# A change to a kernel

A Trainium2 kernel in raw Bass. Each change is traced through the code before it is run; then its result is given, and at the end why.

## The inputs

From the reference program:

~~~python
D_MODEL = 1024
BATCH = 1
SEQ = 512
DEPTH = 2
N_META = 16
NORM_EPS = 1e-6
SSM_D_INNER = 2 * D_MODEL
SSM_HEAD_DIM = 64
SSM_HEADS = SSM_D_INNER // SSM_HEAD_DIM
SSM_GROUPS = 4
SSM_HEADS_PER_GROUP = SSM_HEADS // SSM_GROUPS
SSM_STATE = 128
SSM_CONV = 4
SSM_CHUNK = 256
SSM_CONV_DIM = SSM_D_INNER + 2 * SSM_GROUPS * SSM_STATE
SSM_IN_DIM = SSM_D_INNER + SSM_CONV_DIM + SSM_HEADS
SB_HEAD_DIM = 64
SB_HEADS = D_MODEL // SB_HEAD_DIM
SB_WIDTH = SB_HEADS * SB_HEAD_DIM
SB_Q_BLOCK = 128
D_FF = 256 * ((8 * D_MODEL // 3 + 255) // 256)
FFN_CONV = 3
CHUNK = 64
LEFT_CHUNKS = 8
BAND = LEFT_CHUNKS + 1
ATTN_HEAD_DIM = 64
ATTN_HEADS = D_MODEL // ATTN_HEAD_DIM
MAX_REL = 256
DN_HEAD_DIM = 128
DN_HEADS = D_MODEL // DN_HEAD_DIM
DN_WIDTH = DN_HEADS * DN_HEAD_DIM
CONV_K = 4
D_FF_2 = 4 * D_MODEL
EPS = 1e-6
N_MIXERS = 2
N_ATTN_LAYERS = (DEPTH + 1) // 2
N_DN_LAYERS = DEPTH // 2
_drawn_inputs = setup_inputs
def setup_inputs(seed=0):
    out = dict(first_inputs(seed))
    for name, value in second_inputs(seed + 1).items():
        if name != "x":
            out[name + "_2"] = value
    return out
def setup_inputs(seed=0):
    import zlib
    import numpy as np
    out = dict(_drawn_inputs(seed))
    spreads = {}
    factors = {'kv_norm': 4.79,
     'sb_norm': 8.0,
     'ffn_norm': 2.884,
     'ffn_conv_b': 2.796,
     'attn_norm_2': 8.0,
     'attn_rel_bias_2': 4.111,
     'dn_norm_2': 3.619,
     'dn_head_norm_2': 6.276,
     'mlp_norm_2': 3.118,
     'final_norm_2': 2.872}
    for name, (base, spread) in spreads.items():
        noise = np.random.default_rng([zlib.crc32(name.encode()), seed]).standard_normal(out[name].shape)
        drawn = base * np.exp(spread * noise) if base else spread * noise
        out[name] = jnp.asarray(drawn.astype(out[name].dtype))
    for name, factor in factors.items():
        out[name] = (out[name] * factor).astype(out[name].dtype)
    return out
~~~

## The kernel

This version passes the check below. Parts that the changes do not touch are left out, as marked.

~~~python
from contextlib import ExitStack
import concourse.bass as bass
from concourse import mybir
F32 = mybir.dt.float32
F32R = mybir.dt.float32r
ACT = mybir.ActivationFunctionType
ALU = mybir.AluOpType
AX = mybir.AxisListType.X
P = 128
D = 1024
KT = D // P
META = 16
SEQ = 512
# ... lines 14 to 40 left out
N_CONST = 11 * P + LA
# ... lines 42 to 73 left out
def build_program(nc, slabs, params, x_in, rel_in, consts_in, out):
    ctx = ExitStack()
    with ctx:
        sems = {}
        def S(name):
            if name not in sems:
                sems[name] = ctx.enter_context(nc.semaphore(name))
            return sems[name]
        cursor = [(nc.sbuf_base + 63) // 64 * 64]
        def place(name, shape, dt=F32, at=None):
# ... lines 84 to 86 left out
            if at is None:
                at = cursor[0]
                cursor[0] += (size + 31) // 32 * 32
            return nc.alloc_sbuf_tensor_at(name, shape, dt, offset=at), at
        def sb(name, *shape, dt=F32, at=None):
            return place(name, [P, *shape], dt, at)[0]
# ... lines 93 to 102 left out
        B, B0 = place("mix_b", [P, 5, D])
# ... lines 104 to 112 left out
        sqb, SQB_AT = place("sqb", [P, LA])
# ... lines 114 to 117 left out
        ident = cst[:, 0:P]
# ... lines 119 to 122 left out
        ones = cst[:, 11 * P:N_CONST]
        pad, PAD_AT = place("conv_in", [P, 2, 3 + LA])
# ... lines 125 to 129 left out
        ps = ctx.enter_context(nc.psum_tensor("ps", [P, 8, 512], F32))
        def scratch(prefix, start, size):
            at = [start]
# ... lines 133 to 141 left out
        def col(name, k=0, rows=slice(0, P)):
            return par[rows, PARAM_AT[name] + k:PARAM_AT[name] + k + 1]
# ... lines 144 to 157 left out
        def slab_hi(act, s, i=0):
            n = s + AHEAD
            act.wait_ge(S(f"w_loaded{n % RING}"), 16 * (n // RING + 1) + 16 * i)
            act.activation(w_high[:, n % RING, :], w_raw[:, n % RING, :], ACT.Copy).then_inc(S("w_hi"), 1)
        def slab_lo(dve, s, i=0):
            n = s + AHEAD
            dve.wait_ge(S("w_hi"), n + 1 + 4 * i)
            dve.tensor_tensor(w_low[:, n % RING, :], w_raw[:, n % RING, :],
                              w_high[:, n % RING, :].bitcast(F32), ALU.subtract).then_inc(S("w_lo"), 1)
# ... lines 167 to 216 left out
        def blocks_pe(pe, s, bank, hi, lo, b0, b1, k0, start, stop, T=LA):
# ... lines 218 to 254 left out
        def conv_taps(dve, name, j, i, width, wcol, conv0, T, skip=0):
# ... lines 256 to 259 left out
            for k in range(1, width):
                dve.wait_ge(S("conv"), conv0 + width * j + k + width * 4 * i)
                dve.scalar_tensor_tensor(acc, src[:, off + k:off + k + T], wcol(k), acc,
                                         ALU.mult, ALU.add).then_inc(S("conv"), 1)
# ... lines 264 to 272 left out
        def split_lo(dve, xi, kt, gain, T, gk=0):
            dve.wait_ge(S("x_hi"), KT * xi + kt + 1)
            dve.scalar_tensor_tensor(xl[:, kt, 0:T], hv(kt, T), gain_col(gain, gk + kt),
                                     xh[:, kt, 0:T].bitcast(F32), ALU.mult, ALU.subtract).then_inc(S("x_lo"), 1)
        def residual_dve(dve, name, T, split=None, join=False):
            s0, kgs = SLAB0[name], KGS[name]
            for u in range(KT):
# ... lines 280 to 284 left out
                dve.tensor_tensor(cut(hv(u, T), T), ps_tile((TILE0[name] + u) % 2, T), cut(hv(u, T), T),
                                  ALU.add).then_inc(S("tile_taken"), 1)
# ... lines 287 to 294 left out
        def join_square(act, u):
# ... lines 296 to 298 left out
            act.activation(dst, hv(u, SEQ), ACT.Square, scale=col("final_norm", u)).then_inc(S("join_sq"), 1)
        def join_add(dve, u):
# ... lines 301 to 303 left out
            dve.tensor_tensor(t1[:, 0, 0:SEQ], t1[:, 0, 0:SEQ], cacc[:, u % 2, 0:SEQ], ALU.add).then_inc(S("join_sum"), 1)
        def residual_act(act, name, T, n=None, split=None, join=False, first=0):
            s0, kgs = SLAB0[name], KGS[name]
            for u in range(KT):
# ... lines 308 to 317 left out
                elif n == 9:
# ... lines 319 to 324 left out
                    act.activation(hv(u, T), hv(u, T), ACT.Copy, scale=col("final_norm_2", u)).then_inc(S("y_gain"), 1)
# ... lines 326 to 334 left out
        def stats_pool(pool, n, T):
            for kt in range(1, KT if n < 9 else KT - 1):
# ... lines 337 to 339 left out
                pool.tensor_tensor(sqa[:, 0:T], sqa[:, 0:T], square_of(kt)[:, 0:T], ALU.add).then_inc(S("sumsq"), 1)
# ... lines 341 to 350 left out
        def stats_act(act, n, T):
# ... lines 352 to 357 left out
            act.activation(rstd[:, 0:T], rvar[:, 0:T], ACT.Exp, scale=-0.5).then_inc(S("rstd_ready"), 1)
# ... lines 359 to 370 left out
        def ffn_dve(dve, layer, n, split):
# ... lines 372 to 375 left out
            for r, k in enumerate(FFN_ROUNDS):
# ... lines 377 to 380 left out
                def hid_lo(q, i):
                    dve.wait_ge(S("mid_hi"), mid0 + q + 1 + 2 * i)
                    dve.tensor_tensor(tile_of(ml, q + 2 * i, TD), t1[:, q, 0:TD], tile_of(mh, q + 2 * i, TD).bitcast(F32),
                                      ALU.subtract).then_inc(S("mid_lo"), 1)
                def body(j, i):
# ... lines 386 to 393 left out
                    if j % 2:
                        dve.wait_ge(S("conv"), conv0 + 3 * (j + 1) + 12 * i)
                        dve.wait_ge(S("gate"), g0 + q + 1 + 2 * i)
                        dve.scalar_tensor_tensor(t1[:, q, 0:TD], cacc[:, 1, 0:TD], rcol("ffn_conv_b", tile, 4 * i),
                                                 t2[:, q, 0:TD], ALU.add, ALU.mult).then_inc(S("hidden"), 1)
# ... lines 399 to 405 left out
        def ffn_act(act, layer, n, n_next, split):
# ... lines 407 to 410 left out
            for r, k in enumerate(FFN_ROUNDS):
# ... lines 412 to 416 left out
                def body(j, i):
# ... lines 418 to 424 left out
                    else:
                        act.wait_ge(S("hidden"), g0 + q + 1 + 2 * i)
                        act.activation(tile_of(mh, q + 2 * i, TD), t1[:, q, 0:TD], ACT.Copy).then_inc(S("mid_hi"), 1)
# ... lines 428 to 435 left out
        def mlp_dve(dve, layer, n, split):
            stats_dve(dve, n)
            for r in range(MT // KT):
                name = f"mlp{layer}_up{r}"
                mid0, u0 = MID0[f"mlp{layer}"] + KT * r, 32 * layer + KT * r
                def hid_lo(j, i):
                    dve.wait_ge(S("mid_hi"), mid0 + j + 1 + 4 * i)
                    dve.wait_ge(S("squared"), u0 + j + 1 + 4 * i)
                    dve.tensor_tensor(ml[:, bass.ds(j + 4 * i, 1), 0:SEQ].rearrange("p a t -> p (a t)"),
                                      t2[:, j % 2, 0:SEQ],
                                      mh[:, bass.ds(j + 4 * i, 1), 0:SEQ].rearrange("p a t -> p (a t)").bitcast(F32),
                                      ALU.subtract).then_inc(S("mid_lo"), 1)
# ... lines 448 to 472 left out
        def softplus_act(act, sem, base, x, bias, e, l):
            act.activation(e, x, ACT.Abs, bias=bias).then_inc(sem, 1)
            act.wait_ge(sem, base + 1)
            act.activation(e, e, ACT.Exp, scale=-1.0).then_inc(sem, 1)
            act.wait_ge(sem, base + 2)
            act.activation(l, e, ACT.Ln, bias=1.0).then_inc(sem, 1)
        def softplus_dve(dve, sem, base, act_sem, act_val, x, bias, e, l, u, m, dst, first=1, last=9):
            def step(k, op):
                op.then_inc(sem, 1)
                dve.wait_ge(sem, base + k)
            if first == 1:
                dve.wait_ge(act_sem, act_val)
                step(1, dve.tensor_scalar(u, e, 1.0, -1.0, ALU.add, ALU.add))
                step(2, dve.tensor_scalar(m, u, 0.0, None, ALU.is_equal))
                step(3, dve.tensor_tensor(u, u, m, ALU.add))
                step(4, dve.tensor_tensor(l, l, m, ALU.add))
            if first <= 5 <= last:
                step(5, dve.reciprocal(u, u))
            if last == 9:
                step(6, dve.tensor_tensor(l, l, e, ALU.mult))
                step(7, dve.tensor_tensor(l, l, u, ALU.mult))
                step(8, dve.tensor_scalar(m, x, bias, 0.0, ALU.add, ALU.max))
                step(9, dve.tensor_tensor(dst, m, l, ALU.add))
# ... lines 496 to 519 left out
        def vtok_pe(pe, src, T, sem, base, first, bank=4):
# ... lines 521 to 530 left out
        def vtok_dve(dve, dst, T, first, bank=4):
# ... lines 532 to 697 left out
        def ssd_act(act):
# ... lines 699 to 727 left out
            def group_factor(g, b0):
# ... lines 729 to 735 left out
                act.activation(rstd[:], rvar[:], ACT.Exp, scale=-0.5).then_inc(S("ssd_grs"), 1)
            def group_hi(g, f):
                t = 4 * g + f
                act.wait_ge(S("hg_full"), t + 1)
                act.activation(hg_hi[:, t, :], X[:, t, :], ACT.Copy).then_inc(S("hg_hi"), 1)
            for j in range(XT):
                if j:
                    slab_hi(act, Z0 + j)
                if j == 2:
                    act.preload_act_table_set("natural_log_exp_and_others")
                    softplus_act(act, sem, 0, dt_in[R2, :], col("ssd_dt_bias", 0, R2), row_e, row_l)
                    act.activation(nega[R2, :], col("ssd_a_log", 0, R2), ACT.Exp).then_inc(sem, 1)
                    for rows, k in ((R32, 0), (R_LO, SSM_HEADS), (R_NONE, 0)):
                        act.activation(pick_r[rows, :], ident[rows, k:k + SSM_HEADS], ACT.Copy)
                    act.activation(sel_r[:], ident, ACT.Copy).then_inc(S("ssd_split"), 1)
                if j == 7:
                    act.wait_ge(S("ssd_scan"), 1)
                    act.activation(a_two[R2, 0:LA], a_rows[R2, :], ACT.Copy)
                    act.activation(a_two[R2, LA:LA + META], a_rows[R2, SEQ:LA], ACT.Copy).then_inc(S("ssd_split"), 1)
# ... lines 755 to 784 left out
        def ssd_dve(dve):
# ... lines 786 to 796 left out
            def step_size(first, last):
                softplus_dve(dve, sem, 0, S("ssd_softplus"), 3, dt_in[R2, :], col("ssd_dt_bias", 0, R2), row_e, row_l,
                             row_u, row_m, dt_rows[R2, :], first, last)
            def decay_rows():
# ... lines 801 to 810 left out
                dve.tensor_scalar(later_r[:], causal, 1.0, BIG, ALU.subtract, ALU.mult).then_inc(S("ssd_split"), 1)
            def tokens():
                dve.wait_ge(S("ssd_split"), 3)
                dve.tensor_tensor(a_two[R_LO, 0:LA], a_rows[R_LO, :], a_two[R_LO, 0:LA].bitcast(F32), ALU.subtract)
                dve.tensor_tensor(a_two[R_LO, LA:LA + META], a_rows[R_LO, SEQ:LA], a_two[R_LO, LA:LA + META].bitcast(F32),
                                  ALU.subtract).then_inc(S("ssd_split"), 1)
# ... lines 817 to 866 left out
            def group_lo(g, f):
                t = 4 * g + f
                dve.wait_ge(S("hg_hi"), t + 1)
                dve.tensor_tensor(hg_lo[:, t, :], X[:, t, :], hg_hi[:, t, :].bitcast(F32),
                                  ALU.subtract).then_inc(S("hg_lo"), 1)
            def add_out(w):
# ... lines 873 to 877 left out
                dve.tensor_tensor(cut(h[:, u, :], LA), ps[:, b:b + 2, 0:264], cut(h[:, u, :], LA),
                                  ALU.add).then_inc(S("tile_taken"), 1)
# ... lines 880 to 937 left out
        def ssd_pool(pool):
            for kt in range(1, KT):
# ... lines 940 to 942 left out
                pool.tensor_tensor(sqa[:], sqa[:], first_square(kt), ALU.add).then_inc(S("sumsq"), 1)
# ... lines 944 to 947 left out
            for g in range(GROUPS):
                acc = gsq[g % 2]
                for f in range(4):
# ... lines 951 to 961 left out
                    pool.tensor_tensor(acc[:], acc[:], sqb[:], ALU.add).then_inc(S("ssd_gsq"), 1)
# ... lines 963 to 1125 left out
        def sb_act(act):
            stats_act(act, 2, LA)
            for j in range(KT):
# ... lines 1129 to 1133 left out
                act.activation(mh[:, j, :], h[:, j, :], ACT.Copy, scale=col("sb_norm", j)).then_inc(S("x_hi"), 1)
# ... lines 1135 to 1137 left out
            def softplus_parts(hh):
# ... lines 1139 to 1148 left out
                act.activation(w[0:META, LOFF[4]:LPK], w[0:META, LOFF[4]:LPK], ACT.Exp, scale=-1.0).then_inc(S("sb_e"), 1)
# ... lines 1150 to 1176 left out
            act.activation(tri_r[:], neg_tri, ACT.Copy).then_inc(S("sb_tri"), 1)
# ... lines 1178 to 1192 left out
        def sb_dve(dve):
            stats_dve(dve, 2)
            for j in range(KT):
# ... lines 1196 to 1198 left out
                dve.scalar_tensor_tensor(ml[:, j, :], h[:, j, :], col("sb_norm", j), mh[:, j, :].bitcast(F32),
                                         ALU.mult, ALU.subtract).then_inc(S("x_lo"), 1)
# ... lines 1201 to 1208 left out
            def take_vt(f):
# ... lines 1210 to 1212 left out
                dve.tensor_copy(B[0:META, 4, P * f:P * f + P], ps[0:META, b + 1, 0:P]).then_inc(S("tile_taken"), 1)
# ... lines 1214 to 1230 left out
            def softplus_lo(hh):
                for k in range(3):
# ... lines 1233 to 1235 left out
                    for high, o, e, part in SP_SPLIT:
                        if part == k:
                            op = dve.tensor_tensor(sp_lo[:, hh % 2, o:e], sp_t[:, hh % 2, o:e], high.bitcast(F32), ALU.subtract)
                    op.then_inc(S("sb_sp_lo"), 1)
            def out_lo(hh):
                po, b0 = 64 * (hh % 2), sb_base(hh)
                dve.wait_ge(S("sb_o_hi"), hh + 1)
                for bk, c, l0, m in O_PIECES:
                    op = dve.tensor_tensor(o_lo[po:po + 64, hh // 2, l0:l0 + m], ps[po:po + 64, b0 + bk, c:c + m],
                                           o_hi[po:po + 64, hh // 2, l0:l0 + m].bitcast(F32), ALU.subtract)
                op.then_inc(S("sb_o"), 1)
            def add_out(r, u, bank):
# ... lines 1248 to 1252 left out
                dve.tensor_tensor(cut(hv(u, LT_IN), LT_IN), ps[:, bank:bank + 2, 0:LT_IN // 2], cut(hv(u, LT_IN), LT_IN),
                                  ALU.add).then_inc(S("tile_taken"), 1)
# ... lines 1255 to 1288 left out
        def sb_pool(pool):
# ... lines 1290 to 1298 left out
            def running_sums(hh):
                if hh:
                    pool.wait_ge(S("sb_sums"), 3 * hh)
                for k, (blocks, _, _, _) in enumerate(SB_PARTS):
# ... lines 1303 to 1309 left out
                    for i in blocks:
                        if i in run_t:
# ... lines 1312 to 1318 left out
                            pool.tensor_tensor(sums[:, P:nl], own[:, P:nl], earlier, ALU.add).then_inc(S("sb_run"), 1)
# ... lines 1320 to 1325 left out
        def join_pe(pe):
            pe.wait_ge(S("sumsq"), 7 * 5)
            pe.matmul(ps[:, 4, :], ones[:, 0:P], sqa[:, 0:SEQ], start=True, stop=True)
            pe.wait_ge(S("join_sum"), KT - 1)
            pe.matmul(ps[:, 5, :], ones[:, 0:P], t1[:, 0, 0:SEQ], start=True, stop=True).then_inc(S("stat_ready"), 1)
        def join_dve(dve):
            v = rvar[:, 0:SEQ]
            dve.wait_ge(S("stat_ready"), 5)
            dve.tensor_scalar(v, ps[:, 4, :], EPS / D, EPS * EPS, ALU.mult, ALU.add).then_inc(S("join_var"), 1)
            dve.wait_ge(S("join_var"), 1)
            dve.scalar_tensor_tensor(v, ps[:, 5, :], 1.0 / D, v, ALU.mult, ALU.add).then_inc(S("join_var"), 1)
            stats_dve(dve, 4)
        def join_act(act):
# ... lines 1339 to 1343 left out
            act.activation(rstd[:, 0:SEQ], v, ACT.Exp, scale=-0.5).then_inc(S("rstd_ready"), 1)
            act.wait_ge(S("rstd_ready"), 5)
            act.activation(v, ps[:, 4, :], ACT.Ln, scale=1.0 / D, bias=eps_col[:]).then_inc(S("join_ln"), 1)
            act.wait_ge(S("join_ln"), 1)
            act.activation(v, v, ACT.Exp, scale=-0.5).then_inc(S("join_rstd"), 1)
        def join_state(dve, kt):
            dve.wait_ge(S("join_rstd"), 1)
            dve.wait_ge(S("x_lo"), 48)
            dve.scalar_tensor_tensor(hv(kt, SEQ), hv(kt, SEQ), col("final_norm", kt), rvar[:, 0:SEQ],
# ... lines 1353 to 1359 left out
        rel_q = sb("rel_q_swap", 2 * P, at=SQA_AT)
        rel_t = sb("rel_bias", 2, SEQ, at=B0 + 4 * D * 4)
        v_row = sb("rel_v", SEQ, at=SQB_AT)
# ... lines 1363 to 1381 left out
        def rel_pe(pe):
# ... lines 1383 to 1390 left out
            def v_transposes(f):
                pe.wait_ge(S("tile_taken"), TR0 + 3 * f + 2 + 3)
                for i in range(4):
                    mm = pe.transpose(ps[:, 3, P * i:P * i + P], v_row[:, P * i:P * i + P], ident[:])
                mm.then_inc(S("rel_vt"), 1)
            def scores(hh):
# ... lines 1397 to 1402 left out
                own, other = slice(po, po + 64), slice(64 - po, P - po)
# ... lines 1404 to 1415 left out
            def transposes(hh):
# ... lines 1417 to 1421 left out
                for j in range(4):
                    bk, c = T_AT[j]
                    for i in range(j, 4):
                        mm = pe.transpose(ps[:, bk, c + P * (i - j):c + P * (i - j + 1)],
                                          prob[:, hh % 2, POFF[i] + P * j:POFF[i] + P * j + P], ident[:])
                mm.then_inc(S("rel_t"), 1)
            def values(hh):
# ... lines 1429 to 1435 left out
                for j in range(4):
                    n = SEQ - P * j
                    mm = pe.matmul(ps[po:po + 64, O_BANK, P * j:SEQ], B[:, j, 64 * hh:64 * hh + 64],
# ... lines 1439 to 1479 left out
        def rel_act(act):
# ... lines 1481 to 1484 left out
            def exps(hh):
                act.wait_ge(S("rel_max"), hh + 1)
                for i in range(4):
                    v = prob[:, hh % 2, POFF[i]:POFF[i] + P * (i + 1)]
                    act.activation(v, v, ACT.Exp,
                                   bias=rmax[:, hh % 2, i:i + 1], accum_out=rsum[:, hh % 2, i:i + 1]).then_inc(S("rel_exp"), 1)
            def take_t(hh):
# ... lines 1492 to 1494 left out
                act.activation(probT[:, hh % 2, 0:512], ps[:, 3, :], ACT.Copy).then_inc(S("rel_ta"), 1)
            def out_hi(hh):
                po = 64 * (hh % 2)
                act.wait_ge(S("rel_values"), hh + 1)
                act.activation(mh[po:po + 64, hh // 2, 0:SEQ], ps[po:po + 64, O_BANK, :], ACT.Copy).then_inc(S("rel_o_hi"), 1)
# ... lines 1500 to 1514 left out
        def rel_dve(dve):
# ... lines 1516 to 1530 left out
            def take_vt(f):
                dve.wait_ge(S("rel_vt"), f + 1)
                dve.tensor_copy(B[:, 0:4, P * f:P * f + P], ps[:, 3, :].rearrange("p (a n) -> p a n", a=4))\
                   .then_inc(S("rel_vt_taken"), 1)
            def maxima(hh):
# ... lines 1536 to 1538 left out
                for i in S_ORDER:
# ... lines 1540 to 1544 left out
                    dve.tensor_tensor_reduce(prob[:, hh % 2, POFF[i]:POFF[i] + n], ps[:, bk, c:c + n],
                                             rel_t[:, hh % 2, 384 - P * i:SEQ], 1.0, -BIG, ALU.add, ALU.max,
# ... lines 1547 to 1566 left out
            def out_lo(hh):
                po = 64 * (hh % 2)
                dve.wait_ge(S("rel_o_hi"), hh + 1)
                dve.tensor_tensor(ml[po:po + 64, hh // 2, 0:SEQ], ps[po:po + 64, O_BANK, :],
                                  mh[po:po + 64, hh // 2, 0:SEQ].bitcast(F32), ALU.subtract).then_inc(S("rel_o"), 1)
            def add_out(r, u):
                bank = out_bank(r, u)
# ... lines 1574 to 1578 left out
                dve.tensor_tensor(hv(u, SEQ), ps[:, bank, :], hv(u, SEQ), ALU.add).then_inc(S("tile_taken"), 1)
# ... lines 1580 to 1627 left out
        DH = 8
        CH = 4
        take = scratch("dn_", A0, A_SIZE)
        k_tok = take("k_tok", CH, D)
        big = [take(f"big{i}", CH, P) for i in range(8)]
        t1a = [sb(f"dn_t{i}", CH, P, at=at) for i, at in enumerate(
# ... lines 1634 to 1636 left out
        take_b = scratch("dnb_", B0 + 4 * D * 4, D * 4)
        state = [take_b(f"state{z}", P) for z in range(2)]
        vnew = [take_b(f"vnew{z}", P) for z in range(2)]
        resid = [take_b(f"resid{z}", P) for z in range(2)]
        gc_tok = take_b("gc_tok", CH, DH)
        be_tok = take_b("be_tok", CH, DH)
        nbe_tok = take_b("nbe_tok", CH, DH)
        glast = [take_b(f"glast{z}", CH) for z in range(2)]
        eglast = [take_b(f"eglast{z}", CH) for z in range(2)]
        kfac = [take_b(f"kfac{z}", CH) for z in range(2)]
        dneg = take_b("dneg", 1)
# ... lines 1648 to 1653 stand in the diff
                  cacc[:, 0, 0:SEQ], cacc[:, 1, 0:SEQ], pad[:, 0, 3:3 + SEQ]]
        NL2 = len(l2_buf)
        L2_AFTER = {0: (0, 1, 2), 1: (3,), 2: (4, 5, 6, 7), 3: (8, 9), 4: (10, 11, 12), 5: (13, 14, 15)}
# ... lines 1657 to 1663 stand in the diff
        def bcast4(m):
            return m.rearrange("p (o n) -> p o n", o=1).to_broadcast((P, CH, P))
        def dn_pe(pe):
            gemm(pe, "ab", xh, xl, SEQ, ready=(S("x_lo"), KT * 7), norm=7)
            for name in ("dn_qk", "dn_v"):
                gemm(pe, name, xh, xl, SEQ)
            def to_tokens(src, i, bank, step):
                for f in range(KT):
                    mm = pe.transpose(ps[:, bank + step * (f // 4), P * (f % 4):P * (f % 4 + 1)], src(f)[:, P * i:P * i + P], ident[:])
                mm.then_inc(S("vtok_ready"), 1)
            def after_z(j):
                for u in L2_AFTER.get(j, ()):
# ... lines 1676 to 1678 left out
                    pe.matmul(ps[:, 4 + u % 4, :], ones[:, 0:P], l2_buf[u % NL2], start=True, stop=True).then_inc(S("l2_sum"), 1)
# ... lines 1680 to 1685 left out
                elif j == 5:
                    pe.wait_ge(S("vtok_taken"), 4)
                    pe.wait_ge(S("dn_scan"), CH)
                    pe.wait_ge(S("dn_softplus"), 5)
                    for c in range(CH):
                        pe.transpose(ps[:, 1, 8 * c:8 * c + 8], g_rows[R8, P * c:P * c + P], ident[R8, R8])
                    for c in range(CH):
                        mm = pe.transpose(ps[:, 3, 8 * c:8 * c + 8], ab_t[RB, P * c:P * c + P], ident[RB, RB])
                    mm.then_inc(S("dn_rows_t"), 1)
                elif j == 6:
                    pe.wait_ge(S("dn_tok"), 2)
# ... lines 1697 to 1708 left out
            def out_sums(pr):
                for z in range(2):
                    pe.wait_ge(S("dn_osq"), 2 * pr + z + 1)
                    pe.wait_ge(S("dn_kb"), min(2 * pr + 2 + z + 1, DH))
                    pe.matmul(ps[:, 4 * z + 1, :], ones[:, 0:P], osq[z][:, 0:SEQ], start=True, stop=True)\
                      .then_inc(S("dn_osum"), 1)
            for pr in range(DH // 2):
                both = [(z, 2 * pr + z, 4 * z, buf[z]) for z in range(2)]
                for z, hh, b0, w in both:
                    if pr:
# ... lines 1719 to 1728 stand in the diff
                        pe.wait_ge(S("dn_oraw"), hh - 1)
                        pe.wait_ge(S("dn_state"), 8 * (pr - 1) + 6 + z + 1)
                    for c in range(CH):
                        pe.matmul(ps[:, b0 + 2, P * c:P * c + P], kc(hh, c), w[KB][:, c, :], start=True, stop=True)
# ... lines 1733 to 1736 left out
                for z, hh, b0, w in both:
                    pe.wait_ge(S("dn_l0"), hh + 1)
                    pe.wait_ge(S("dn_glast"), hh + 1)
                    for c in range(CH):
                        mm = pe.transpose(ps[:, b0, P * c:P * c + P], w[KB][:, c, :], ident[:])
# ... lines 1742 to 1744 left out
                for k in range(1, 7):
# ... lines 1746 to 1758 left out
                    for z, hh, b0, w in both if k < 6 else ():
                        pe.wait_ge(S("dn_xt"), 14 * pr + 2 * k + z + 1)
                        for c in range(CH):
                            mm = pe.transpose(ps[:, b0 + 2, P * c:P * c + P], w[XTM][:, c, :], ident[:])
# ... lines 1763 to 1782 left out
            out_sums(DH // 2 - 1)
            pe.wait_ge(S("dn_oln"), DH)
            pe.wait_ge(S("dn_o"), 1)
            gemm(pe, "dn_out", mh, ml, SEQ, ready=(S("dn_o"), 0))
        def dn_act(act):
            stats_act(act, 7, SEQ)
            slabs_act(act, "ab")
# ... lines 1790 to 1792 left out
            def l2_factors(g):
# ... lines 1794 to 1796 left out
                for u in range(4 * g, 4 * g + 4):
                    act.wait_ge(S("l2_ln"), u + 1)
                    act.activation(l2_buf[u % NL2], l2_buf[u % NL2], ACT.Exp, scale=-0.5).then_inc(S("l2_r"), 1)
            sem = S("dn_softplus")
            for j in range(KT):
                if j:
# ... lines 1803 to 1815 stand in the diff
            def z_gates():
                for j in range(KT):
                    act.wait_ge(S("tile_taken"), taken("dn_z", j, 0))
                    act.activation(zd_t[:, j, 0:SEQ], zd_t[:, j, 0:SEQ], ACT.Silu).then_inc(S("dn_z_silu"), 1)
                act.preload_act_table_set("natural_log_exp_and_others")
            act.wait_ge(S("slab_done"), SLAB0["dn_out"])
            for i, n in ((0, 5), (3, 7)):
                act.wait_ge(S("vtok_ready"), n)
                act.activation(k_tok[:, i, 0:SEQ], ps[:, K_BANKS[i][0], :], ACT.Copy)
                act.activation(k_tok[:, i, SEQ:2 * SEQ], ps[:, K_BANKS[i][0] + K_BANKS[i][1], :], ACT.Copy)\
                   .then_inc(S("k_tokens"), 1)
            def out_squares(pr):
                for z in range(2):
                    act.wait_ge(S("dn_sp"), 8 * pr + 6 + z + 1)
                    act.activation(osq[z][:, 0:SEQ], ps[:, 4 * z + 2, :], ACT.Square).then_inc(S("dn_osq"), 1)
            def out_factors(pr):
                for z in range(2):
                    act.wait_ge(S("dn_osum"), 2 * pr + z + 1)
                    act.activation(osq[z][:, 0:SEQ], ps[:, 4 * z + 1, :], ACT.Ln, scale=1.0 / P,
                                   bias=eps_col[:]).then_inc(S("dn_oln"), 1)
                for z in range(2):
                    act.wait_ge(S("dn_oln"), 2 * pr + z + 1)
                    act.activation(osq[z][:, 0:SEQ], osq[z][:, 0:SEQ], ACT.Exp, scale=-0.5).then_inc(S("dn_ors"), 1)
            def out_hi(pr):
                for z in range(2):
                    hh = 2 * pr + z
                    act.wait_ge(S("dn_ofull"), 2 * hh + 2)
                    act.activation(mh[:, hh, 0:SEQ], zd_t[:, hh, 0:SEQ], ACT.Copy).then_inc(S("dn_o_hi"), 1)
            for pr in range(DH // 2):
                both = [(z, 2 * pr + z, 4 * z, buf[z]) for z in range(2)]
                for z, hh, b0, w in both:
                    act.wait_ge(S("dn_bc"), hh + 1)
# ... lines 1848 to 1852 left out
                    act.activation(w[DM][:], w[DM][:], ACT.Exp, scale=-1.0).then_inc(S("dn_edm"), 1)
                for z, hh, b0, w in both:
                    act.activation(w[QG][:].rearrange("p a b -> p (a b)"), ps[:, b0, :], ACT.Exp).then_inc(S("dn_egc"), 1)
                    act.activation(glast[z][:], ps[:, b0, P - 1:SEQ:P], ACT.Copy).then_inc(S("dn_glast"), 1)
                    act.wait_ge(S("dn_glast"), hh + 1)
                    for c in range(CH):
                        act.activation(kfac[z][:, c:c + 1], gc_tok[:, c, hh:hh + 1], ACT.Exp, scale=-1.0,
# ... lines 1860 to 1862 left out
                    act.activation(eglast[z][:], glast[z][:], ACT.Exp).then_inc(S("dn_kf"), 1)
                if pr:
                    out_factors(pr - 1)
                for k in range(1, 7):
                    for z, hh, b0, w in both:
# ... lines 1868 to 1870 left out
                        act.activation(w[DM][:].rearrange("p a b -> p (a b)"), ps[:, b0, :], ACT.Copy).then_inc(S("dn_w"), 1)
                    z = k % 2
                    if k in (2, 3):
                        for c in range(CH):
                            op = act.activation(buf[z][BV][:, c, :], B[:, c, P * (2 * pr + z):P * (2 * pr + z) + P], ACT.Copy,
                                                scale=be_tok[:, c, 2 * pr + z:2 * pr + z + 1])
                        op.then_inc(S("dn_bv"), 1)
                    elif k in (4, 5):
# ... lines 1879 to 1882 left out
                        for c in range(CH):
                            op = act.activation(buf[z][KD][:, c, :], k_tok[:, c, P * (2 * pr + z):P * (2 * pr + z) + P], ACT.Copy,
# ... lines 1885 to 1889 left out
            out_factors(DH // 2 - 1)
            out_hi(DH // 2 - 1)
            residual_act(act, "dn_out", SEQ, 8, (8, "mlp_norm_2", KT))
        def dn_dve(dve):
            stats_dve(dve, 7)
            dve.wait_ge(S("levels_loaded"), 16)
            dve.memset(pad[:, :, 0:3], 0.0)
            slab_lo(dve, SLAB0["ab"])
            dve.wait_ge(S("stat_ready"), 7)
            dve.wait_ge(S("sumsq"), 7 * 7)
            take_scaled(dve, "ab", 0, 0, ab_t[:, 0:SEQ], SEQ)
            conv_stage_dve(dve, "dn_qk", 24, "dn_conv_w_2", CONV0["dn_in"], SEQ)
# ... lines 1902 to 1915 stand in the diff
                    t = l2_tile(u)
                    dve.wait_ge(S("l2_r"), u + 1)
                    dve.scalar_tensor_tensor(X[:, t, 0:SEQ], X[:, t, 0:SEQ], P ** -0.5 if t < 8 else 1.0,
                                             l2_buf[u % NL2], ALU.mult, ALU.mult).then_inc(S("l2_done"), 1)
            def take_tokens(dst, i, n, bank, step):
                dve.wait_ge(S("vtok_ready"), n + 1)
                dve.tensor_copy(dst[:, i, 0:SEQ], ps[:, bank, :])
                dve.tensor_copy(dst[:, i, SEQ:2 * SEQ], ps[:, bank + step, :]).then_inc(S("vtok_taken"), 1)
            lows_begin(dve, "dn_z")
            for j in range(KT):
# ... lines 1926 to 1933 left out
                if 1 <= j <= 4:
                    take_tokens(B, j - 1, j - 1, 1, 2)
                elif j == 5:
                    dve.wait_ge(S("dn_rows_t"), 1)
                    dve.tensor_copy(gc_tok[:].rearrange("p a b -> p (a b)"), ps[:, 1, 0:32]).then_inc(S("dn_tok"), 1)
                    dve.tensor_copy(be_tok[:].rearrange("p a b -> p (a b)"), ps[:, 3, 0:32]).then_inc(S("dn_tok"), 1)
                if j in (3, 4):
                    l2_apply(j - 3)
# ... lines 1942 to 1948 stand in the diff
               .then_inc(S("dn_nbe"), 1)
            dve.wait_ge(S("dn_nbe"), 1)
            def norm_out(hh):
                o, g = v_tmp[:, hh, 0:SEQ], zd_t[:, hh, 0:SEQ]
                dve.wait_ge(S("dn_ors"), hh + 1)
                dve.wait_ge(S("dn_oraw"), hh + 1)
                dve.scalar_tensor_tensor(o, o, col("dn_head_norm_2"), osq[hh % 2][:, 0:SEQ],
# ... lines 1956 to 1960 left out
            def out_lo(pr):
                for z in range(2):
                    hh = 2 * pr + z
                    dve.wait_ge(S("dn_o_hi"), hh + 1)
                    dve.tensor_tensor(ml[:, hh, 0:SEQ], zd_t[:, hh, 0:SEQ], mh[:, hh, 0:SEQ].bitcast(F32),
                                      ALU.subtract).then_inc(S("dn_o"), 1)
            for pr in range(DH // 2):
                both = [(z, 2 * pr + z, 4 * z, buf[z]) for z in range(2)]
                for z, hh, b0, w in both:
                    dve.wait_ge(S("dn_bc"), hh + 1)
                    dve.tensor_tensor(w[KB][:].rearrange("p a b -> p (a b)"), X[:, 8 + hh, 0:SEQ], ps[:, b0 + 1, :],
                                      ALU.mult).then_inc(S("dn_kb"), 1)
                def first_update(z, hh, b0, w):
                    dve.wait_ge(S("dn_l0"), hh + 1)
                    dve.tensor_tensor(w[XTM][:], bcast4(ident[:]), w[KB][:], ALU.subtract).then_inc(S("dn_xt"), 1)
                def untransposed(z, hh, b0, w):
                    dve.wait_ge(S("dn_pw"), 14 * pr + z + 1)
                    dve.tensor_tensor(w[XM][:], bcast4(ident[:]), ps[:, b0, :].rearrange("p (a b) -> p a b", a=CH),
                                      ALU.subtract).then_inc(S("dn_xm"), 1)
# ... lines 1980 to 1997 left out
                for k in range(1, 7):
                    for z, hh, b0, w in both:
                        dve.wait_ge(S("dn_px"), 12 * pr + 2 * (k - 1) + z + 1)
                        v = w[XTM][:].rearrange("p a b -> p (a b)")
                        dve.tensor_tensor(v, v, ps[:, b0 + 1, :], ALU.subtract).then_inc(S("dn_xt"), 1)
# ... lines 2003 to 2012 left out
                for c in range(CH):
                    if c:
                        for z, hh, b0, w in both:
                            dve.wait_ge(S("dn_ks"), 6 * pr + 2 * (c - 1) + z + 1)
                            dve.scalar_tensor_tensor(resid[z][:], ps[:, b0, 0:P], nbe_tok[:, c, hh:hh + 1], w[BV][:, c, :],
                                                     ALU.mult, ALU.add).then_inc(S("dn_resid"), 1)
# ... lines 2019 to 2021 left out
                    for z, hh, b0, w in both:
                        dve.wait_ge(S("dn_sp"), 8 * pr + 2 * c + z + 1)
                        if c:
                            dve.wait_ge(S("dn_state"), 8 * pr + 2 * (c - 1) + z + 1)
                            op = dve.scalar_tensor_tensor(state[z][:], state[z][:], eglast[z][:, c:c + 1], ps[:, b0 + 3, 0:P],
                                                          ALU.mult, ALU.add)
# ... lines 2028 to 2033 left out
            norm_out(DH - 2)
            norm_out(DH - 1)
            out_lo(DH // 2 - 1)
            residual_dve(dve, "dn_out", SEQ, (8, "mlp_norm_2", KT))
        def dn_pool(pool):
# ... lines 2039 to 2055 left out
            for pr in range(DH // 2):
# ... lines 2057 to 2179 left out
        def _(dve):
            dve.sem_inc(S("tile_taken"), 2)
            dve.memset(eps_col[:], EPS)
            dve.memset(pad[:, :, 0:3], 0.0).then_inc(S("pad_zero"), 1)
# ... lines 2184 to 2194 left out
def slab_rows(np, w, cols=None):
    k, m = w.shape
    kg = -(-k // D)
    w = np.pad(w, ((0, kg * D - k), (0, -m % P)))
    w = w.reshape(kg, KT, P, w.shape[1] // P, P)
    return np.ascontiguousarray(w.transpose(3, 0, 2, 1, 4)).reshape(-1, P, D)
# ... lines 2201 to 2206 stand in the diff
    lead = w.shape[:-1]
    return w.reshape(*lead, 2, FT, P).swapaxes(-3, -2).reshape(*lead, 2 * FF)
def host_arrays(np, a):
    ssd = a["ssd_w_in"][0]
    z, xs, bc, dt = np.split(ssd, [SSM_IN, 2 * SSM_IN, 2 * SSM_IN + 1024], axis=1)
    slabs = [slab_rows(np, w) for w in (np.concatenate([dt, dt], axis=1), bc, xs, z)]
    o = slab_rows(np, a["ssd_w_out"][0]).reshape(4, 2, 2, P, 2, 512)
    slabs.append(o.transpose(2, 4, 0, 3, 1, 5).reshape(-1, P, D))
    def ffn(layer):
        up, down = interleave(np, a["ffn_w_up"][layer]), a["ffn_w_down"][layer]
        at = 0
        for k in FFN_ROUNDS:
            slabs.append(slab_rows(np, up[:, 2 * P * at:2 * P * (at + k)]))
            slabs.append(slab_rows(np, down[P * at:P * (at + k)]))
            at += k
    def mlp(layer):
        for r in range(MT // KT):
            slabs.append(slab_rows(np, a["mlp_w_up_2"][layer][:, D * r:D * (r + 1)]))
            slabs.append(slab_rows(np, a["mlp_w_down_2"][layer][D * r:D * (r + 1)]))
    ffn(0)
    kv, q, o = [slab_rows(np, w) for w in (a["w_kv"], a["sb_w_q"][0], a["sb_w_o"][0])]
    slabs += [kv[:8], np.stack([kv[8:], q], axis=1).reshape(-1, P, D)]
    slabs += [o.reshape(4, 2, P, 2, 512)[:, :, :, r].transpose(0, 2, 1, 3).reshape(4, P, D) for r in range(2)]
    ffn(1)
    q, k, v = [slab_rows(np, w) for w in np.split(a["attn_w_qkv_2"][0], 3, axis=1)]
    slabs += [np.stack([k, q, v], axis=1).reshape(-1, P, D)]
    o = slab_rows(np, a["attn_w_o_2"][0])
    slabs += [o.reshape(4, 2, P, 2, 512)[:, :, :, r].transpose(0, 2, 1, 3).reshape(4, P, D) for r in range(2)]
# ... lines 2235 to 2240 stand in the diff
    conv_b = np.concatenate([a["ssd_conv_b"][0][SSM_IN:], a["ssd_conv_b"][0][:SSM_IN]])
    values = {
        "ssd_norm": tiles_of(a["ssd_norm"][0]), "ssd_conv_w": tiles_of(conv), "ssd_conv_b": tiles_of(conv_b),
        "ssd_dt_bias": column(np, np.tile(a["ssd_dt_bias"][0], 2)), "ssd_a_log": column(np, np.tile(a["ssd_a_log"][0], 2)),
        "ssd_d_skip": tiles_of(np.repeat(a["ssd_d_skip"][0], SSM_IN // SSM_HEADS)),
        "ssd_gate_norm": tiles_of(a["ssd_gate_norm"][0]), "kv_norm": tiles_of(a["kv_norm"]),
        "sb_norm": tiles_of(a["sb_norm"][0]), "ffn_norm": tiles_of(a["ffn_norm"].reshape(-1)),
        "ffn_conv_w": np.concatenate([tiles_of(interleave(np, a["ffn_conv_w"][i]).T) for i in range(2)], axis=1),
# ... lines 2249 to 2255 stand in the diff
    params = np.concatenate([values[n] for n, _ in PARAM_COLS], axis=1)
    assert params.shape == (P, N_PARAM)
    x = np.concatenate([a["meta_tokens"], a["x"][0]], axis=0).T
    gap = np.arange(P)[:, None] - (np.arange(SEQ)[None, :] - 384)
# ... lines 2260 to 2262 left out
    one = np.ones((P, P))
    consts = np.concatenate([r == c, -one, -1.0 * (r >= c), r <= c, *level, np.ones((P, LA))], axis=1)
    return {
        "slabs": np.concatenate(slabs, axis=0), "params": params,
        "x": x.reshape(KT, P, LA).transpose(1, 0, 2), "rel": rel, "consts": consts.astype(np.float32),
    }
def kernel(**inputs):
# ... lines 2270 to 2281 left out
    return np.ascontiguousarray(y.transpose(2, 1, 0)).reshape(1, SEQ, D)
~~~

## The check

Each version is built for the chip and then run in the instruction-level simulator with its race detector on. The run must end, and the outputs must be finite and agree with the reference within bounds. A version can fail by a data race, a semaphore race, a deadlock, NaN or inf, wrong values, a read of memory that it has not written, or a refusal by the build. The simulator fills memory that was never written with NaN and refuses most reads of bytes that still belong to an earlier tile.

## Change 1, to the kernel above

~~~diff
--- before.py
+++ after.py
@@ -1648,6 +1648,11 @@
         KB, QG, BV, DM, LT, PM, XM, XTM, KD = range(9)
         buf = [big[0:9], big[9:18]]
         R8, RB = slice(0, DH), slice(32, 32 + DH)
+        R8_TWO = slice(0, 64 + DH)
+        R8_LO, RB_LO = slice(64, 64 + DH), slice(96, 96 + DH)
+        rows_r = sb("dn_rows_r", SEQ, dt=F32R, at=SQB_AT)
+        split_r = sb("dn_split", SEQ, dt=F32R, at=B0 + 4 * D * 4)
+        pick_rows = take_b("pick_rows", 2 * DH, dt=F32R)
         osq = [sqa, rstd]
         l2_buf = [sqa[:, 0:SEQ], t1[:, 0, 0:SEQ], t1[:, 1, 0:SEQ], t2[:, 0, 0:SEQ], t2[:, 1, 0:SEQ],
                   big[16][:].rearrange("p a b -> p (a b)"), big[17][:].rearrange("p a b -> p (a b)"),
@@ -1657,7 +1662,7 @@
         K_BANKS = ((1, 2), (4, 1), (6, 1), (1, 2))
         def l2_tile(u):
             return (u + 8) % 16
-        row_buf = [B[R8, k, 0:SEQ] for k in range(5)]
+        row_buf = [B[R8_TWO, k, 0:SEQ] for k in range(5)]
         ab_t, g_rows = sqb, rvar
         def kc(hh, c):
             return X[:, 8 + hh, P * c:P * c + P]
@@ -1719,10 +1724,11 @@
                         pe.wait_ge(S("dn_vnew"), 8 * (pr - 1) + 6 + z + 1)
                     elif z:
                         pe.wait_ge(S("vtok_taken"), 6)
-                    pe.matmul(ps[:, b0, :], ident[R8, hh:hh + 1].to_broadcast((DH, P)), g_rows[R8, 0:SEQ],
-                              start=True, stop=True)
-                    pe.matmul(ps[:, b0 + 1, :], ident[RB, 32 + hh:33 + hh].to_broadcast((DH, P)), ab_t[RB, 0:SEQ],
-                              start=True, stop=True).then_inc(S("dn_bc"), 1)
+                    else:
+                        pe.wait_ge(S("dn_tok"), 3)
+                    for bank, k in ((b0, hh), (b0 + 1, DH + hh)):
+                        mm = pe.matmul(ps[:, bank, :], pick_rows[:, k:k + 1].to_broadcast((P, P)), rows_r[:], start=True, stop=True)
+                    mm.then_inc(S("dn_bc"), 1)
                 for z, hh, b0, w in both:
                     pe.wait_ge(S("dn_kb"), hh + 1)
                     if pr:
@@ -1803,13 +1809,19 @@
                     slab_hi(act, SLAB0["dn_z"] + j)
                 if j == 0:
                     act.preload_act_table_set("natural_log_exp_and_others")
-                    softplus_act(act, sem, 0, ab_t[R8, 0:SEQ], col("dn_dt_bias_2", 0, R8), row_buf[0], row_buf[1])
-                    act.activation(dneg[R8, :], col("dn_a_log_2", 0, R8), ACT.Exp).then_inc(sem, 1)
+                    softplus_act(act, sem, 0, ab_t[R8_TWO, 0:SEQ], col("dn_dt_bias_2", 0, R8_TWO), row_buf[0], row_buf[1])
+                    act.activation(dneg[R8_TWO, :], col("dn_a_log_2", 0, R8_TWO), ACT.Exp).then_inc(sem, 1)
+                    act.activation(ab_t[RB_LO, 0:SEQ], ab_t[RB_LO, 0:SEQ], ACT.Sigmoid)
                     act.activation(ab_t[RB, 0:SEQ], ab_t[RB, 0:SEQ], ACT.Sigmoid).then_inc(sem, 1)
                 elif j in (2, 3, 5, 6):
                     if j == 2:
                         act.preload_act_table_set("natural_log_exp_and_others")
                     l2_factors((2, 3, 5, 6).index(j))
+            act.wait_ge(S("dn_rows_t"), 1)
+            act.activation(split_r[R8_LO, :], g_rows[R8_LO, 0:SEQ], ACT.Copy)
+            act.activation(split_r[RB_LO, :], ab_t[RB_LO, 0:SEQ], ACT.Copy)
+            act.activation(rows_r[R8, :], g_rows[R8, 0:SEQ], ACT.Copy)
+            act.activation(rows_r[RB, :], ab_t[RB, 0:SEQ], ACT.Copy)
             act.wait_ge(S("dn_tok"), 1)
             act.activation(nbe_tok[:].rearrange("p a b -> p (a b)"), gc_tok[:].rearrange("p a b -> p (a b)"),
                            ACT.Exp).then_inc(sem, 1)
@@ -1902,14 +1914,14 @@
             conv_stage_dve(dve, "dn_v", 40, "dn_conv_w_2", CONV0["dn_in"] + 64, SEQ)
             sem = S("dn_rows")
             def decay_rows():
-                softplus_dve(dve, sem, 0, S("dn_softplus"), 3, ab_t[R8, 0:SEQ], col("dn_dt_bias_2", 0, R8), *row_buf)
+                softplus_dve(dve, sem, 0, S("dn_softplus"), 3, ab_t[R8_TWO, 0:SEQ], col("dn_dt_bias_2", 0, R8_TWO), *row_buf)
                 dve.wait_ge(S("dn_softplus"), 4)
-                dve.tensor_scalar(dneg[R8, :], dneg[R8, :], -1.0, None, ALU.mult).then_inc(sem, 1)
+                dve.tensor_scalar(dneg[R8_TWO, :], dneg[R8_TWO, :], -1.0, None, ALU.mult).then_inc(sem, 1)
                 dve.wait_ge(sem, 10)
-                dve.tensor_scalar(row_buf[3], row_buf[4], dneg[R8, :], None, ALU.mult).then_inc(sem, 1)
+                dve.tensor_scalar(row_buf[3], row_buf[4], dneg[R8_TWO, :], None, ALU.mult).then_inc(sem, 1)
                 dve.wait_ge(sem, 11)
                 for c in range(CH):
-                    dve.tensor_tensor_scan(g_rows[R8, P * c:P * c + P], ones[R8, 0:P], row_buf[3][:, P * c:P * c + P], 0.0,
+                    dve.tensor_tensor_scan(g_rows[R8_TWO, P * c:P * c + P], ones[R8_TWO, 0:P], row_buf[3][:, P * c:P * c + P], 0.0,
                                            ALU.mult, ALU.add).then_inc(S("dn_scan"), 1)
             def l2_apply(g):
                 for u in range(4 * g, 4 * g + 4):
@@ -1942,7 +1954,12 @@
                 elif j == 6:
                     l2_apply(2)
                     l2_apply(3)
+            dve.tensor_tensor(pick_rows[:, 0:DH], ident[:, 0:DH], ident[:, 64:64 + DH], ALU.add)
+            dve.tensor_tensor(pick_rows[:, DH:2 * DH], ident[:, 32:32 + DH], ident[:, 96:96 + DH], ALU.add)
             dve.wait_ge(S("dn_softplus"), 6)
+            dve.tensor_tensor(rows_r[R8_LO, :], g_rows[R8_LO, 0:SEQ], split_r[R8_LO, :].bitcast(F32), ALU.subtract)
+            dve.tensor_tensor(rows_r[RB_LO, :], ab_t[RB_LO, 0:SEQ], split_r[RB_LO, :].bitcast(F32), ALU.subtract)\
+               .then_inc(S("dn_tok"), 1)
             dve.wait_ge(S("dn_tok"), 2)
             dve.scalar_tensor_tensor(nbe_tok[:].rearrange("p a b -> p (a b)"), nbe_tok[:].rearrange("p a b -> p (a b)"),
                                      -1.0, be_tok[:].rearrange("p a b -> p (a b)"), ALU.mult, ALU.mult)\
@@ -2201,6 +2218,8 @@
 def tiles_of(a):
     n = a.shape[0] // P
     return a.reshape(n, P, -1).transpose(1, 0, 2).reshape(P, -1)
+def twice(np, v):
+    return np.concatenate([np.pad(v, (0, 56)), v])
 def column(np, a):
     return np.pad(a.reshape(-1, 1), ((0, P - a.size), (0, 0)))
 def interleave(np, w):
@@ -2235,6 +2254,7 @@
     mlp(0)
     dn = a["dn_w_in_2"][0]
     ab = np.concatenate([np.pad(dn[:, 4 * D:4 * D + 8], ((0, 0), (0, 24))), dn[:, 4 * D + 8:]], axis=1)
+    ab = np.concatenate([np.pad(ab, ((0, 0), (0, 24))), ab], axis=1)
     slabs += [slab_rows(np, w) for w in (ab, dn[:, :4 * D], a["dn_w_o_2"][0])]
     mlp(1)
     conv = np.concatenate([a["ssd_conv_w"][0][:, SSM_IN:], a["ssd_conv_w"][0][:, :SSM_IN]], axis=1).T
@@ -2249,7 +2269,7 @@
         "ffn_conv_b": np.concatenate([tiles_of(interleave(np, a["ffn_conv_b"][i])) for i in range(2)], axis=1),
         "final_norm": tiles_of(a["final_norm"]), "attn_norm_2": tiles_of(a["attn_norm_2"][0]),
         "dn_norm_2": tiles_of(a["dn_norm_2"][0]), "dn_conv_w_2": tiles_of(a["dn_conv_w_2"][0].T),
-        "dn_a_log_2": column(np, a["dn_a_log_2"][0]), "dn_dt_bias_2": column(np, a["dn_dt_bias_2"][0]),
+        "dn_a_log_2": column(np, twice(np, a["dn_a_log_2"][0])), "dn_dt_bias_2": column(np, twice(np, a["dn_dt_bias_2"][0])),
         "dn_head_norm_2": column(np, a["dn_head_norm_2"][0]), "mlp_norm_2": tiles_of(a["mlp_norm_2"].reshape(-1)),
         "final_norm_2": tiles_of(a["final_norm_2"]),
     }
~~~

### Trace

1. The diff, in order.
- Setup: R8_TWO = 0:72, R8_LO = 64:72, RB_LO = 96:104. rows_r is F32R at SQB_AT, split_r is F32R at B0 + 4*D*4, and pick_rows (16 columns) comes from take_b.
- row_buf: partitions widen from 0:8 to 0:72.
- dn_pe: two fp32 K=8 matmuls become two F32R K=128 matmuls with pick_rows and rows_r. pr = 0, z = 0 gains a wait on dn_tok 3.
- dn_act: softplus and dneg run on 0:72, one sigmoid is added on 96:104, and four copies follow dn_rows_t.
- dn_dve: decay_rows runs on 0:72. Two adds build pick_rows, two subtracts build the low rows, and dn_tok gains a third increment.
- Host: twice() pads bias and a_log, and the ab columns are duplicated.

2. Host layout. Old ab is 8 + 24 + 8 = 40 columns. The new one pads 40 to 64 and appends 40, giving 104. Columns 0:8 and 64:72 hold the decay inputs, 32:40 and 96:104 hold beta. slab_rows pads to 128 with zeros. twice gives 8 + 56 + 8 = 72 values, with the copy at 64. The layout matches R8_LO and RB_LO, and the slab count stays one.

3. pick_rows. Column k (0..7) is ident column k plus ident column 64+k, so it has ones at partitions k and 64+k. Column 8+k has ones at 32+k and 96+k. All other partitions hold zero. The product is the high plus the low row of head k. Both adds are on DVE, ahead of the dn_tok increment for which PE waits. Both inputs start at partition 0, so quadrants agree.

4. Do the unused partitions of rows_r hold finite data? rows_r shares sqb's bytes with ab_t. take_scaled writes `ab_t[:, 0:SEQ]` on all 128 partitions, and the padded weight columns give zero. Zero times finite is harmless. How a builder check would treat F32-written bytes read as F32R is not in the printed lines.

5. Does split_r destroy anything live? It covers bytes 0..2047 of B block 4, which are row_buf[4] and also state0/1 and vnew0/1 (4 * 512 bytes). row_buf[4] is last read by the multiply into row_buf[3], ahead of the scans. PE waits `S("dn_scan"), CH` before the transposes that raise dn_rows_t, and ACT waits dn_rows_t before writing split_r. The DVE reads of split_r precede its pair loop. gc_tok starts at 3072, outside. First writes to state by the pool, if any, are left out. take_b: 6*512 + 3*128 = 3456; six 16-byte items and dneg, even at 32 bytes each, make 3680; pick_rows adds 64, inside 4096.

6. Semaphore counts. dn_softplus: softplus 1, 2, 3; dneg 4; sigmoid RB 5; the nbe Exp 6. The added sigmoid and the four copies carry no increment, so old waits on 4, 5 and 6 keep their meaning. DVE waits 6 before subtracting, and ACT's queue is strict FIFO with the copies ahead of the Exp. dn_tok: two at j == 5, a third after the loop. PE at j == 6 waits 2, the pair loop waits 3. No cycle appears: ACT needs dn_rows_t and dn_tok 1, both before DVE's wait on 6.

7. In-place rows. ACT writes rows_r[0:8] over old dt inputs and rows_r[32:40] over beta. PE's transposes of ab_t[RB] are complete by dn_rows_t. DVE writes 64:72 over old dt inputs and 96:104 over itself after ACT's split copies. The low rows follow from g - round(g). These orders hold.

8. Now the widened softplus at j == 0. ACT issues Abs on `ab_t[R8_TWO, 0:SEQ]`, Exp, Ln (dn_softplus 3), then Exp into dneg (4), then
`act.activation(ab_t[RB_LO, 0:SEQ], ab_t[RB_LO, 0:SEQ], ACT.Sigmoid)` and
`act.activation(ab_t[RB, 0:SEQ], ab_t[RB, 0:SEQ], ACT.Sigmoid).then_inc(sem, 1)`.
RB is 32:40. R8_TWO is 0:72 and contains RB. Does any other engine still read ab_t[32:40] at that moment?

9. On DVE, softplus_dve has x = `ab_t[R8_TWO, 0:SEQ]`. It waits dn_softplus 3, then runs steps 1 to 7 on e, l, u, m, each waiting on dn_rows. Step 8 is `dve.tensor_scalar(m, x, bias, 0.0, ALU.add, ALU.max)`, which reads ab_t partitions 0:72, free 0:512. Seven dependent DVE operations separate it from dn_softplus 3.

10. Is the ACT sigmoid on 32:40 ordered against step 8? ACT between Ln and this sigmoid has no wait: the j == 0 block is printed whole, and neither dneg nor either sigmoid waits on dn_rows. From DVE's side, the waits of `softplus_dve` before step 8 are dn_softplus 3 and dn_rows 1..7. The wait for 4 comes after step 9, and 5 is only awaited by PE. Neither direction has an edge. In the old code x was 0:8, disjoint from 32:40. The new overlap is eight partitions by 512 floats, read by DVE and written by ACT.

11. Could timing or dead values hide it? The polluted rows 32:40 of row_buf[3..4] and g_rows are never used, so values stay right: PE picks only g rows 0:8 and 64:72. The race detector judges order, not use. The added sigmoid on 96:104 lies outside 0:72 and is clean. The dneg rows are ordered by the wait for 4.

12. Remaining places. row_buf[0..3] on more partitions lies in B blocks that take_tokens writes from j = 1 on, on the same DVE. The placement of the decay_rows call is in left-out lines. The scan writes g_rows[0:72], and the split reads 64:72, produced by that scan. Banks b0 and b0+1 are unchanged, and the pr > 0 waits remain.

13. Weighing. The values, layout and counts look right. The unordered pair is ACT's in-place Sigmoid on ab_t[32:40] against DVE's step 8 read of ab_t[0:72], present on every run. It should be reported as a data race before anything later matters. A builder complaint about F32R operands is a lesser possibility.

Verdict before the run: it fails with a data race (chance of passing: 8 in 100).

### Result

The version read memory that it had not written, or went out of bounds.

~~~text
RuntimeError: Attempt to read data for sbuf tensor dn_rows_r_146 (id: 103) accessed memory that's potentially conflicting with
  - sqb_68 (line 90, 
~~~

## Trying a fix

The message says that a read through dn_rows_r meets bytes still owned by sqb, the first of the owners it lists; its text is cut there. The read is the new PE matmul with `rows_r[:]`, 128 partitions. Writes through rows_r cover only 0:8, 32:40, 64:72 and 96:104, so the other 96 keep the bytes that take_scaled wrote through `ab_t`, which is sqb. Step 4 judged them only finite. The repair must write every partition through rows_r. Whole quadrants of 32 do this from legal starts, and split_r must widen with them. One early full copy would take ab_t's bytes before DVE reads their low rows. The same widening to 0:72 made the overlap with the Sigmoid on 32:40 of step 10, for which the patch adds a wait for dn_rows 8.

~~~diff
--- before.py
+++ after.py
@@ -1649,6 +1649,6 @@
         buf = [big[0:9], big[9:18]]
         R8, RB = slice(0, DH), slice(32, 32 + DH)
-        R8_TWO = slice(0, 64 + DH)
-        R8_LO, RB_LO = slice(64, 64 + DH), slice(96, 96 + DH)
+        R8_TWO = slice(0, 96)
+        R8_LO, RB_LO = slice(64, 96), slice(96, P)
         rows_r = sb("dn_rows_r", SEQ, dt=F32R, at=SQB_AT)
         split_r = sb("dn_split", SEQ, dt=F32R, at=B0 + 4 * D * 4)
@@ -1812,4 +1812,6 @@
                     softplus_act(act, sem, 0, ab_t[R8_TWO, 0:SEQ], col("dn_dt_bias_2", 0, R8_TWO), row_buf[0], row_buf[1])
                     act.activation(dneg[R8_TWO, :], col("dn_a_log_2", 0, R8_TWO), ACT.Exp).then_inc(sem, 1)
+                elif j == 1:
+                    act.wait_ge(S("dn_rows"), 8)
                     act.activation(ab_t[RB_LO, 0:SEQ], ab_t[RB_LO, 0:SEQ], ACT.Sigmoid)
                     act.activation(ab_t[RB, 0:SEQ], ab_t[RB, 0:SEQ], ACT.Sigmoid).then_inc(sem, 1)
@@ -1821,6 +1823,6 @@
             act.activation(split_r[R8_LO, :], g_rows[R8_LO, 0:SEQ], ACT.Copy)
             act.activation(split_r[RB_LO, :], ab_t[RB_LO, 0:SEQ], ACT.Copy)
-            act.activation(rows_r[R8, :], g_rows[R8, 0:SEQ], ACT.Copy)
-            act.activation(rows_r[RB, :], ab_t[RB, 0:SEQ], ACT.Copy)
+            act.activation(rows_r[0:32, :], g_rows[0:32, 0:SEQ], ACT.Copy)
+            act.activation(rows_r[32:64, :], ab_t[32:64, 0:SEQ], ACT.Copy)
             act.wait_ge(S("dn_tok"), 1)
             act.activation(nbe_tok[:].rearrange("p a b -> p (a b)"), gc_tok[:].rearrange("p a b -> p (a b)"),
~~~

The four quadrants now make rows_r whole, and the extra rows are finite and meet zeros in pick_rows. Both Sigmoids follow DVE step 8, and dn_softplus still counts 4, 5, 6. The new wait could deadlock only if decay_rows needs ACT work beyond slab_hi of j = 1. It likely runs by j = 1, ahead of take_tokens, since take_tokens overwrites row_buf[0] at j = 1. No space is added. A hidden ownership or race fault around split_r and state remains possible. Chance of passing: 72 in 100.

The patched version passed the check.

The run confirms that writing all four quadrants through `rows_r` ends the ownership refusal, so the patch ends the reported fault. That part of it only quiets the check: the added rows meet zeros in `pick_rows`, as the unwritten ones did, so the products stay the same. The patch was not run on a chip. The `dn_rows` 8 wait was never tested alone. No run reported the Sigmoid pair, so the wait's need is unproven. The forecast guessed at the left-out `decay_rows` call, and no deadlock came. The wait gives up any overlap of both Sigmoids with softplus steps 1 to 8.

## Why change 1 failed

The deciding rule is the simulator's, stated with the check: most reads of bytes that still belong to an earlier tile are refused, as here under a new name. Before the change PE read `g_rows[R8, 0:SEQ]` and `ab_t[RB, 0:SEQ]`, each under the name that wrote it.

On a chip the printed code suggests no harm (not run). The 96 partitions are those to which the padded weights give zero in `take_scaled`, and `pick_rows` is zero there, so they add nothing. Only the checker objects.

The trace in hindsight. Step 4 stood at the right place and closed it on values: "Zero times finite is harmless." It assumed that bytes written through `ab_t` may be read through `rows_r`, and moved its doubt to F32 against F32R. The check's own text says that most reads of an earlier tile's bytes are refused.

Steps 8 to 10 found that the Sigmoid on `ab_t[RB]` has no printed edge to softplus step 8, which reads `ab_t[R8_TWO]`. The failing run reported ownership instead of the race that step 13 expected, and the patched version orders the pair with its wait for `dn_rows` 8. But the refused matmul waits for dn_tok 3, which DVE raises after softplus step 8 and its wait for dn_softplus 6, so both sides of the pair had run before the refusal and no race was reported. Step 10's "Neither direction has an edge" and step 13's "present on every run" claimed more than the printed lines show: the call of `decay_rows` and any wait ahead of it stand in left-out lines. Step 11's reading of the detector stays untested. The sums in step 5 and the counts in step 6 hold.

To carry over. When a change places a second tensor name over live bytes, compare the partitions written under the new name with the full extent of each read under it. Zero weights on the unwritten partitions do not satisfy this checker.
